# Encoder layer: windowed attention with sinks, then gated Fourier mixing

A Trainium2 kernel in Tile, and a series of changes to it. Each change is traced through the code, then its result is given.

The kernel walks five chunks of 512 tokens: each chunk is normalised, projected to K and V, and then run through eight head pairs of windowed attention, with the projections and the output product woven between score blocks. Operands are split into high and low F32R parts, and `matmul3` sums three products in PSUM. In the attention loop, iteration n issues the scores of two new blocks while the two old blocks are transposed, split by `parts` and multiplied with V. `spt` tiles hold most scores, and tag `bank` supplies the other PSUM tiles of the loop. Tile orders data through semaphores; `seq` and `pe` add compile-time order on ACT, DVE and PE, and `fourier_phase` then does the mixing, gating and final norm.

## The inputs

The reference program's inputs, by name, type and shape:

~~~text
x_prompt: float32 [1, 2048, 1024]
x_sample: float32 [1, 512, 1024]
rel_bias: float32 [32, 16]
attn_norm: float32 [1, 1024]
attn_w_in: float32 [1, 1024, 2560]
attn_w_out: float32 [1, 1024, 1024]
attn_sink: float32 [1, 16]
fourier_norm: float32 [1, 1024]
fourier_w_gate: float32 [1, 1024, 1024]
fourier_w_out: float32 [1, 1024, 1024]
final_norm: float32 [1024]
~~~

## The kernel

This version passes the check below. Parts that the changes do not touch are left out, as marked.

~~~python
import math
from collections import namedtuple
from contextlib import ExitStack
import concourse.bass as bass
from concourse import mybir
from concourse.masks import make_identity
from concourse._compat import with_exitstack
F32 = mybir.dt.float32
F32R = mybir.dt.float32r
BF16 = mybir.dt.bfloat16
I32 = mybir.dt.int32
AF = mybir.ActivationFunctionType
ALU = mybir.AluOpType
PSUM = bass.MemoryType.PSUM
ISSUE = mybir.DependencyInfo(mybir.DependencyClass.NoSync, mybir.DependencyReason.DATA)
DRAM = bass.MemoryType.DRAM
P = 128
D = 1024
SEQ = 2048
DEC = 512
T = SEQ + DEC
KD = D // P
NH = 16
HD = 64
EPS = 1e-6
WARM = 12
BIG = 1.0e30
LINE = 512
LATE = (8, 9)
AGAIN = (0, 10, 11, 12)
CH = 512
CHUNKS = [(2048, SEQ, T), (0, 0, SEQ), (512, 0, SEQ), (1024, 0, SEQ), (1536, 0, SEQ)]
def f32(ap):
    return ap.bitcast(F32)
@with_exitstack
def encoder(
    ctx, tc, x, xT, w_in, w_out, rel_bias, sink, g0, onehot, w_gate, w_fout, g1, gf, chan, tabs, mirror, y_prompt, y_sample
):
    nc = tc.nc
    PE, ACT, DVE, POOL, SP = nc.tensor, nc.scalar, nc.vector, nc.gpsimd, nc.sync
    cpool = ctx.enter_context(tc.tile_pool(name="cpool", bufs=1))
    main = ctx.enter_context(tc.tile_pool(name="main", bufs=1))
    xp = ctx.enter_context(tc.tile_pool(name="xp", bufs=1))
    wstack = ctx.enter_context(ExitStack())
    wp = wstack.enter_context(tc.tile_pool(name="wp", bufs=1, side="right"))
    dram = ctx.enter_context(tc.tile_pool(name="dram", bufs=1, space=DRAM))
    psum = ctx.enter_context(tc.tile_pool(name="psum", bufs=5, space=PSUM))
    ident = cpool.tile([P, P], F32, name="ident")
    make_identity(nc, ident)
    mhalf = cpool.tile([P, 8], F32, name="mhalf")
    POOL.memset(mhalf, -0.5)
    g0s = cpool.tile([P, KD], F32, name="g0s")
    ACT.dma_start(g0s, g0.rearrange("(k p) -> p k", p=P))
    x1d = dram.tile([T, D], F32, name="x1d")
    s2d = [dram.tile([n, D], F32, name=f"s2d{i}") for i, n in enumerate((SEQ, DEC))]
    odd = dram.tile([3, 2, P, D], F32, name="odd")
    gsd = dram.tile([4, P, D], F32, name="gsd")
    wsd = [dram.tile([P, 2, D], F32R, name=f"wsd{i}") for i in range(28)]
    evd = dram.tile([3, 2, P, D], F32, name="evd")
    sumd = [[dram.tile([P, 2, 512], F32, name=f"sumd{r}_{k}") for k in range(4)] for r in range(2)]
    b21d = [dram.tile([P, 2, 512], F32R, name=f"b21d{k}") for k in range(4)]
    fbd = [dram.tile([P, 2, 512], F32R, name=f"fbd{k}") for k in range(KD)]
    ftd = {w: [dram.tile([P, 2, 512], F32R, name=f"f{w}d{k}") for k in range(4)] for w in ("T1", "T2", "T3", "N4")}
    god = {k1: [dram.tile([P, D], F32, name=f"god{k1}_{i}") for i in range(2)] for k1 in (7, 3, 5)}
    def bank(name):
        return psum.tile([P, 512], F32, tag="bank", name=name)
    def xtile(shape, dtype, name):
        return xp.tile(shape, dtype, align_bytes=LINE, tag="x", bufs=4, name=name)
    def htile(shape, dtype, name):
        return main.tile(shape, dtype, align_bytes=LINE, tag="hT", bufs=8, name=name)
    def inv_rms(ss, n, name, place=lambda ins: None):
        inv = main.tile([P, 8], F32, tag="inv", bufs=2, name=name)
        place(DVE.tensor_scalar(inv[:, :n], ss[:, :n], 1.0 / D, EPS, ALU.mult, ALU.add))
        POOL.tensor_tensor(inv[:, :n], inv[:, :n], mhalf[:, :n], ALU.pow)
        return inv
    def matmul3(out, a, b, start, stop, more=False):
        for i, j in ((0, 0), (0, 1), (1, 0)):
            pe(PE.matmul(out, a[i], b[j], start=start and i + j == 0, stop=stop and i == 1, skip_group_check=more))
    def fetch_w(n, name, late=None):
        w32 = stage[late is not None or n > 19 or n in (6, 7, 18, 19)](f"w32{name}")
        load = SP.dma_start(w32, w_in[n] if n < 20 else w_out[(n - 20) // 4, (n - 20) % 4])
        if late:
            after(load, late)
        last_fetch[0] = load
        return w32
    def load_w(c, n, name, lo_engine=None, late=None, w32=None):
        w = wp.tile([P, 2, D], F32R, align_bytes=LINE, tag="w", bufs=4, name=f"w{name}")
        if c == 1 and n in AGAIN:
            w32 = xtile([P, D], F32, f"w32{name}")
            SP.dma_start(w32, w_in[n])
            ACT.copy(w[:, 0], w32)
            DVE.tensor_tensor(w[:, 1], w32, f32(w[:, 0]), ALU.subtract)
            POOL.dma_start(f32(wsd[n]), f32(w))
            return w[:, 0], w[:, 1]
        if c:
            SP.dma_start(f32(w), f32(wsd[n]))
            return w[:, 0], w[:, 1]
        if w32 is None:
            w32 = fetch_w(n, name, late)
        ACT.copy(w[:, 0], w32)
        if lo_engine is None:
            for i in range(4):
                cs = slice(i * 256, i * 256 + 256)
                POOL.tensor_tensor(w[:, 1, cs], w32[:, cs], f32(w[:, 0, cs]), ALU.subtract)
        else:
            lo_engine.tensor_tensor(w[:, 1], w32, f32(w[:, 0]), ALU.subtract)
        if late or n not in LATE + AGAIN:
            (SP if lo_engine else POOL).dma_start(f32(wsd[n]), f32(w))
        return w[:, 0], w[:, 1]
    stage, res_tile, ready, chain, last_fetch = [], [], {}, {}, [None]
    def after(ins, anchor):
        if anchor is not None:
            tc.add_manual_dep(ins.ins, anchor.ins.name, ISSUE, reason="issue order")
    def seq(engine, ins):
        after(ins, chain.get(engine))
        chain[engine] = ins
        return ins
    def pe(ins):
        return seq(PE, ins) if PE in chain else ins
    def attention_phase():
        with ExitStack() as es:
            ap = es.enter_context(tc.tile_pool(name="attn", bufs=1))
            spsum = es.enter_context(tc.tile_pool(name="spsum", bufs=1, space=PSUM))
            stage.append(lambda name: wp.tile([P, D], F32, align_bytes=LINE, tag="uT", bufs=8, name=name))
            stage.append(lambda name: xtile([P, D], F32, name))
            def stats(c):
                tok, lo_t, hi_t = CHUNKS[c]
                nt = min(640, hi_t - tok) // P
                ss = main.tile([P, 8], F32, tag="ss", bufs=2, name=f"ss{c}")
                xs = []
                def one(i):
                    if i:
                        sq = ACT.activation(xs[i - 1], xs[i - 1], AF.Square, accum_out=ss[:, i - 1 : i])
                        if c > 1:
                            seq(ACT, sq)
                        else:
                            after(sq, last_exp[0])
                    if i < nt:
                        xs.append(xtile([P, D], F32, f"xs{c}_{i}"))
                        after(SP.dma_start(xs[i], x[tok + i * P : tok + (i + 1) * P, :]), last_exp[0])
# ... lines 141 to 143 left out
            def spread(c, inv, place=None):
                tok, lo_t, hi_t = CHUNKS[c]
                nt = min(640, hi_t - tok) // P
                if c:
                    invb = ap.tile([P, 640], F32, tag="invb", name=f"invb{c}")
                else:
                    invb = main.tile([P, 512], F32, tag="xr", bufs=3, name=f"invb{c}")
                for i0 in range(0, nt, 4):
                    m = min(4, nt - i0)
                    ps = bank(f"ib{c}_{i0}") if place is None else place
                    for i in range(m):
                        PE.transpose(ps[:, i * P : (i + 1) * P], inv[:, i0 + i : i0 + i + 1].to_broadcast([P, P]), ident)
                    ACT.copy(invb[:, i0 * P : (i0 + m) * P], ps[:, : m * P])
                return invb
            def make_h(c, invb, between={}):
                tok, lo_t, hi_t = CHUNKS[c]
                n = min(640, hi_t - tok)
                hs, halo = [], []
                for k in range(KD):
                    if invb is None:
                        if k % 2 == 0:
                            xk2 = wp.tile([P, 2, CH], F32, align_bytes=LINE, tag="uT", bufs=8, name=f"xk{c}_{k}")
                        xk = xk2[:, k % 2]
                    else:
                        xk = xtile([P, D], F32, f"xk{c}_{k}")[:, :640]
                    SP.dma_start(xk[:, :n], xT[k * P : (k + 1) * P, tok : tok + n])
                    if invb is not None:
                        last_mul[0] = POOL.tensor_tensor(xk[:, :n], xk[:, :n], invb[:, :n], ALU.mult)
                        after(last_mul[0], last_evac[0])
                    h = main.tile([P, 2, CH], F32R, align_bytes=LINE, tag="hT", bufs=8, name=f"h{c}_{k}")
                    gk = g0s[:, k : k + 1]
                    hi = ACT.activation(h[:, 0, :], xk[:, :CH], AF.Copy, scale=gk)
                    lo = DVE.scalar_tensor_tensor(h[:, 1, :], xk[:, :CH], gk, f32(h[:, 0, :]), ALU.mult, ALU.subtract)
                    after(hi, last_u[0])
                    after(lo, last_u[1])
                    hs.append((h[:, 0], h[:, 1]))
                    if k in between:
                        between[k]()
                    if n > CH:
                        if k % 4 == 0:
                            hl = ap.tile([P, 4, 2, P], F32R, align_bytes=LINE, tag="qab", bufs=2, name=f"hl{c}_{k}")
                        ACT.activation(hl[:, k % 4, 0], xk[:, CH:], AF.Copy, scale=gk)
                        DVE.scalar_tensor_tensor(
                            hl[:, k % 4, 1], xk[:, CH:], gk, f32(hl[:, k % 4, 0]), ALU.mult, ALU.subtract
                        )
                        halo.append((hl[:, k % 4, 0], hl[:, k % 4, 1]))
                return hs, halo
            idle = ap.tile([P, 512], BF16, tag="s", bufs=2, name="idle")
            DVE.memset(idle, 0.0)
            ps = bank("idle")
            for i in range(WARM):
                PE.matmul(ps, idle[:, :P], idle, start=True, stop=True)
            last_u = [None, None]
            wk = wp.tile([P, 2, D], F32R, align_bytes=LINE, tag="w", bufs=4, name="wk0_0")
            wk32 = stage[0]("w32k0_0")
            def half(i):
                cs = slice(i * 512, i * 512 + 512)
                (SP, ACT)[i].dma_start(wk32[:, cs], w_in[8, :, cs])
                return lambda: (
                    tc.keep_in_program_order(ACT.copy(wk[:, 0, cs], wk32[:, cs])),
                    DVE.tensor_tensor(wk[:, 1, cs], wk32[:, cs], f32(wk[:, 0, cs]), ALU.subtract),
                )
            halves = [half(i) for i in range(2)]
            halves[0]()
            early = [(wk[:, 0], wk[:, 1])]
            hs, halo = make_h(0, None, {0: halves[1], 3: lambda: early.append(load_w(0, 9, "k0_1", DVE))})
            def bias_rows():
                rowd = dram.tile([NH, 512], F32, name="rowd")
                rb = ap.tile([33, NH], F32, tag="tmp", bufs=2, name="rb")
                DVE.memset(rb[32:33], 1.0)
                SP.dma_start(rb[:32], rel_bias)
                oh = ap.tile([33, 512], F32, tag="s", bufs=2, name="oh")
                SP.dma_start(oh, onehot)
                bp = bank("bp")
                PE.matmul(bp[:NH], rb, oh, start=True, stop=True)
                brow = ap.tile([NH, 512], F32, tag="tmp", bufs=2, name="brow")
                DVE.tensor_copy(brow, bp[:NH])
                POOL.dma_start(rowd, brow)
                sk = ap.tile([P, NH], F32, tag="sk", name="sk")
                SP.dma_start(sk, bass.AP(sink.tensor, sink.offset, [[0, P], [1, NH]]))
                DVE.tensor_scalar(sk, sk, -1.0, None, ALU.mult)
                return rowd, sk
            spt = []
            for i in range(3):
                spt.append(spsum.tile([P, 512], F32, name=f"spt{i}"))
            def zeros(s):
                for cs in (slice(0, 2), slice(386, 388)):
                    DVE.memset(s[:, cs], 0.0)
            kall = ap.tile([P, 4, 2, 768], F32R, align_bytes=LINE, name="kwin")
# ... lines 233 to 239 left out
            def kv_proj(c, hs, halo, norms=None, early=None):
# ... lines 241 to 248 left out
                def evac_k(t, ps, n, wc):
                    ps = scaled(ps, invb, f"k{t}")
                    for j in range(2):
                        kw = kwin[2 * t + j]
                        sp = ps[j * 64 : j * 64 + 64, :n]
                        cs = slice(wc, wc + n)
                        for rows in (slice(0, 64), slice(64, 128)):
                            ACT.copy(kw[rows, 0, cs], sp)
                            DVE.tensor_tensor(kw[rows, 1, cs], sp, f32(kw[rows, 0, cs]), ALU.subtract)
                wk = early or [load_w(c, 8 + t, f"k{c}_{t}", DVE) for t in range(2)]
                def wslice(w, k, c0, n):
                    hi, lo = w[k // 4]
                    ks = slice((k % 4) * 256 + c0, (k % 4) * 256 + c0 + n)
                    return hi[:, ks], lo[:, ks]
                def cols(h, c0, n):
                    return h[0][:, c0 : c0 + n], h[1][:, c0 : c0 + n]
                kps = [spt[1 + t][:, :n] for t in range(2)]
                for k in range(KD):
                    for t in range(2):
                        matmul3(kps[t], wslice(wk, k, t * P, P), cols(hs[k], own0, n), k == 0, k == KD - 1)
                if halo:
                    ps = bank(f"kh{c}")[:, :256]
                    for k in range(KD):
                        matmul3(ps, halo[k], wslice(wk, k, 0, 256), k == 0, k == KD - 1)
                    kh = ap.tile([P, 256], F32, tag="tmp", bufs=2, name=f"kh{c}")
                    ACT.copy(kh, ps)
                wv = []
                if norms is not None:
                    wv.append(load_w(c, 10, f"v{c}_0", DVE))
                    inv = norms()
# ... lines 279 to 285 left out
                for i0 in range(0, len(blocks), 4):
# ... lines 287 to 293 left out
                    for i, (src, c0, b) in enumerate(group):
                        v = ap.tile([P, 4, 2, HD], F32R, align_bytes=LINE, tag="v", bufs=6, name=f"v{c}_{b}")
                        vp = ps[i].rearrange("p (g d) -> p g d", g=4)
                        sc = 0.5
                        if inv is not None:
                            sc = ap.tile([P, 1], F32, tag="vsc", bufs=2, name=f"vsc{c}_{b}")
# ... lines 300 to 303 left out
                if norms is not None:
                    for t in range(2):
                        evac_k(t, kps[t], n, own0 + P)
                if halo:
                    pt = bank(f"kht{c}")[:, :256]
                    for t in range(2):
                        PE.transpose(pt[:, t * P : t * P + P], kh[:, t * P : t * P + P], ident)
                        evac_k(t, pt[:, t * P : t * P + P], P, CH + P)
                for t in range(3):
                    zeros(spt[t])
                return invb
            def qg_proj(c, p, hs, res, invb=None):
                steps = []
                st = {}
                def fetch():
                    for which, n in (("q", p), ("g", 12 + p)):
                        st["w32" + which] = fetch_w(n, f"{which}{c}_{p}")
                def load():
                    for which, n in (("q", p), ("g", 12 + p)):
                        st[which] = load_w(c, n, f"{which}{c}_{p}", None if p else DVE, w32=st.get("w32" + which))
                def mm(which, k):
                    if k == 0:
                        st["ps" + which] = bank(f"{which}p{c}_{p}")
                    ks = slice(k * P, (k + 1) * P)
                    w = st[which]
                    matmul3(st["ps" + which], (w[0][:, ks], w[1][:, ks]), hs[k], k == 0, k == KD - 1)
                def evac_q():
                    ps = scaled(st["psq"], invb, f"q{p}")
                    qab = ap.tile([P, 2, CH], F32R, align_bytes=LINE, tag="qab", bufs=2, name=f"qab{c}_{p}")
                    seq(ACT, ACT.activation(qab[:, 0], ps, AF.Copy, scale=-0.125))
                    lo = DVE.scalar_tensor_tensor(qab[:, 1], ps, -0.125, f32(qab[:, 0]), ALU.mult, ALU.subtract)
                    seq(DVE, lo)
                    res["q"] = qab
                def evac_g():
                    ps = scaled(st["psg"], invb, f"g{p}")
                    th = ap.tile([P, CH], F32, tag="tmp", bufs=2, name=f"th{c}_{p}")
                    seq(ACT, ACT.activation(th, ps, AF.Tanh, scale=0.5))
                    s = ap.tile([P, CH], F32, tag="s", bufs=2, name=f"s{c}_{p}")
                    seq(DVE, DVE.scalar_tensor_tensor(s, th, 1.0, ps, ALU.add, ALU.mult))
                    res["s"] = s
                def one(which, evac, k):
                    mm(which, k)
                    if k == KD - 1:
                        if c == p == 0 and which == "g":
                            late.append(evac)
                        else:
                            evac()
                for which, evac in (("q", evac_q), ("g", evac_g)):
                    steps += [lambda which=which, evac=evac, k=k: one(which, evac, k) for k in range(KD)]
                return fetch, load, steps
            def attention(c, p, res, uTs):
# ... lines 355 to 357 left out
                def start(behind=None):
                    bt = ap.tile([P, 2, 386], F32, tag="bias", bufs=2, name=f"b{c}_{p}")
# ... lines 360 to 365 left out
                    uT = wp.tile([P, 2, CH], F32R, align_bytes=LINE, tag="uT", bufs=8, name=f"uT{c}_{p}")
                    uTs.append((uT[:, 0], uT[:, 1]))
                    st["uT"] = uT
                def sinks():
# ... lines 370 to 372 left out
                    if p:
                        seq(ACT, ends)
                def span(b):
                    gb = tok // P + b
                    k0 = 1 if tok + b * P == lo_t else 0
                    k1 = 2 if tok + (b + 1) * P == hi_t else 3
                    return gb, k0, k1
                def scores(b, banks):
                    gb, k0, k1 = span(b)
                    for i, (qp, kp) in enumerate(((0, 0), (0, 1), (1, 0))):
                        for j in range(2):
                            rows = slice(64 * j, 64 * j + 64)
                            pe(PE.matmul(
                                banks[j][:, 2 + k0 * P : 2 + k1 * P],
                                res["q"][rows, qp, b * P : (b + 1) * P],
                                kwin[g][rows, kp, b * P + k0 * P : b * P + k1 * P],
                                start=i == 0,
                                stop=i == 2,
                            ))
                    for j in range(2):
                        st["ps", b, j] = banks[j]
# ... lines 394 to 396 left out
                def biased(b, j):
                    e0, e1 = edges(b)
                    ps = st.pop(("ps", b, j))
                    s = st[b, j] = ap.tile([P, 388], F32, tag="S", bufs=5, name=f"S{c}_{p}_{b}_{j}")
                    seq(DVE, DVE.tensor_tensor_reduce(
                        out=s[:, e0:e1], in0=ps[:, 1 + e0 : 1 + e1], in1=st["bias"][:, j, 386 - e1 : 386 - e0][:, ::-1],
                        scale=1.0, scalar=3.0e38, op0=ALU.add, op1=ALU.min, accum_out=s[:, 386:387],
                    ))
                def exps(b, j):
                    e0, e1 = edges(b)
                    s = st[b, j]
                    last_exp[0] = seq(ACT, ACT.activation(
                        s[:, e0:e1], s[:, e0:e1], AF.Exp, bias=s[:, 386:387], scale=-1.0, accum_out=s[:, 387:388]
                    ))
                def divide(b, j):
# ... lines 412 to 415 left out
                    if j > b % 2:
                        seq(ACT, ACT.activation(s[:, ks], s[:, ks], AF.Copy, scale=den))
                    elif c:
                        seq(DVE, DVE.tensor_scalar(s[:, ks], s[:, ks], den, None, ALU.mult))
                    else:
                        seq(DVE, DVE.tensor_scalar(s[:, ks], s[:, ks], den, None, ALU.mult, ALU.add, accum_out=s[:, 386:387]))
                def transp(b):
                    gb, k0, k1 = span(b)
                    ss = [st.pop((b, j)) for j in range(2)]
                    if b % 2 == 0:
                        st["pts"] = ap.tile([P, 2, 2, 3, 2, P], F32R, align_bytes=LINE, tag="pt", bufs=1, name=f"pts{c}_{p}_{b}")
                    ps = st["pt", b] = [
                        bank(f"pt{c}_{p}_{b}_{h}")[:, :384].rearrange("p (k j q) -> p k j q", k=3, j=2) for h in range(2)
                    ]
                    for j in range(2):
                        for kb in range(k0, k1):
                            for h in range(2):
                                rows = slice(64 * h, 64 * h + 64)
                                pe(PE.transpose(
                                    ps[h][:, kb, j, :], ss[j][rows, 1 + kb * P : 1 + (kb + 1) * P], ident[rows, rows]
                                ))
                def parts(b):
                    gb, k0, k1 = span(b)
                    for h, ps in enumerate(st.pop(("pt", b))):
                        hi, lo = (st["pts"][:, i, b % 2, k0:k1, :, 64 * h : 64 * h + 64] for i in range(2))
                        seq(ACT, ACT.copy(hi, ps[:, k0:k1]))
                        seq(DVE, DVE.tensor_tensor(lo, ps[:, k0:k1], f32(hi), ALU.subtract))
                def av(b):
                    gb, k0, k1 = span(b)[0], span(b)[1], span(b + 1)[2]
                    pts = st.pop("pts")
                    out = st["av"] = bank(f"av{c}_{p}_{b}")
                    by_b = out.rearrange("p (b c) -> p b c", b=2)
                    todo = [(gb, slice(1, 4, 2), by_b), (gb + 1, slice(2, 5, 2), by_b)]
                    if k0 == 0:
                        todo.append((gb - 1, 0, out[:, :256]))
                    if k1 == 3:
                        todo.append((gb + 2, 5, out[:, 256:]))
                    for n, (kb, at, to) in enumerate(todo):
                        v = vblk[kb][:, g].rearrange("p a d -> p (a d)")
                        for part in range(2):
                            pt = pts[:, part].rearrange("p b k h q -> p (b k) (h q)")[:, at]
                            pe(PE.matmul(
                                to, v, pt, start=n == part == 0, stop=part == 1 and n in (1, len(todo) - 1),
                                skip_group_check=n > 1,
                            ))
                def out_evac(b):
                    ps = st.pop("av").rearrange("p (b h q) -> p b h q", b=2, h=2)
                    t2 = ap.tile([64, 2, 2, P], F32, tag="t2", bufs=1, name=f"t2{c}_{p}_{b}")
# ... lines 464 to 468 left out
                    else:
                        o, eng = ap.tile([P, 2, P], F32, tag="o", bufs=2, name=f"o{c}_{p}_{b}"), POOL
# ... lines 471 to 483 left out
            def out_proj(c, uTs):
                tok = CHUNKS[c][0]
                steps = []
                st = {}
                def mm(half, k, tiles):
                    if k == 0 and 3 in tiles:
                        st["ps"] = (spt if half == 0 else []) + [bank(f"op{c}_{half}_{i}") for i in range(3 * (1 - half), 4)]
                    if k % 2 == 0 and 3 in tiles:
                        st["w", k // 2] = load_w(c, 20 + half * 4 + k // 2, f"o{c}_{half}_{k}")
                    hi, lo = st["w", k // 2]
                    ws = slice((k % 2) * 512, (k % 2) * 512 + 512)
                    for i in tiles:
                        cs = slice(i * P, (i + 1) * P)
                        a = (uTs[k][0][:, cs], uTs[k][1][:, cs])
                        matmul3(st["ps"][i], a, (hi[:, ws], lo[:, ws]), k == 0, k == KD - 1)
                inner = c < len(CHUNKS) - 1
                load_q, store_q = SP if inner else POOL, POOL
                def residual(half, i, place=None):
                    if place is None:
                        place = main.tile([P, 512], F32, tag="xr", bufs=3, name=f"xr{c}_{half}_{i}")
# ... lines 504 to 508 left out
                def places():
                    t = ap.tile([P, 6, 512], F32, align_bytes=LINE, tag="pt", bufs=1, name=f"xrl{c}")
# ... lines 511 to 587 left out
            def store():
                while stores:
                    after(SP.dma_start(*stores.pop(0)), last_exp[0])
            late = []
            stores = []
            AT = (1, 4, 6, 9, 13, 17, 18, 20, 23, 26, 27, 32, 33)
            EXTRA = {c: dict(zip(AT, gate_sums(c - 1) + out_sums(c - 1))) for c in range(1, 5)}
            for steps in EXTRA.values():
                steps.update({i: store for i in (7, 12, 22, 30, 37)})
            def quarters(place, k):
                t = ready["B", k] = place([P, 2, 512], F32, f"w32B_{k}")
                for half, r in enumerate((2 * k, 2 * k + 1)):
                    after(SP.dma_start(t[:, half], w_gate[half, r // 2, :, (r % 2) * 512 : (r % 2) * 512 + 512]), last_exp[0])
            def ahead():
                def transform():
                    t = ready["table"] = ap.tile([P, 640], F32, tag="invb", name="chan32")[:, :512]
                    after(POOL.dma_start(t, chan[:, 0].rearrange("p a c -> p (a c)")), last_exp[0])
                def even_odd():
                    t = ready["chan"] = xtile([P, 2, 2, 256], F32R, "chan_sb")
                    src = ready["table"].rearrange("p (a n o) -> p o a n", a=2, o=2)
                    for kk in range(2):
                        for odd in range(2):
                            seq(ACT, ACT.activation(
                                t[:, kk, :, odd * P : (odd + 1) * P], src[:, odd], AF.Copy, scale=-1.0 if kk and odd else 1.0
                            ))
                def rows(i):
                    t = ready["x", i] = htile([P, D], F32, f"x1_{16 + i}")
                    after(SP.dma_start(t, x1d[SEQ + i * P : SEQ + (i + 1) * P, :]), last_exp[0])
# ... lines 616 to 628 left out
            AHEAD = ahead()
# ... lines 630 to 632 left out
            def first_norms():
                bias.extend(bias_rows())
                return [s() for s in stats(0)][-1]
            for c in range(len(CHUNKS)):
# ... lines 637 to 672 left out
                def extra(i):
# ... lines 674 to 684 left out
                        AHEAD[i]()
                    if c == 0 and i % 8 == 3 and 1 <= i // 8 < 3:
                        load_w(0, LATE[i // 8 - 1], f"late{i // 8}", late=last_exp[0])
                fourth = bank(f"s{c}")
                zeros(fourth)
                for n in range(17):
                    new = (at[n // 2], 2 * (n % 2)) if n < 16 else None
                    old = (at[(n - 1) // 2], 2 * ((n - 1) % 2)) if n else None
                    behind = None
                    if c == 0 and n in (8, 10):
                        fetches[n // 2 + 2]()
# ... lines 696 to 698 left out
                    if n % 2 and n // 2 + 2 < 8:
                        loads[n // 2 + 2]()
                    chain.setdefault(PE, None)
                    if new:
                        new[0].scores(new[1], spt[:2])
                    if old:
                        for b in range(2):
                            old[0].transp(old[1] + b)
                    if new:
                        for j in range(2):
                            new[0].biased(new[1], j)
                        new[0].scores(new[1] + 1, (spt[2], spt[0] if n else fourth))
                    if n == 15:
                        for j in range(2):
                            new[0].biased(new[1] + 1, j)
                    if old:
                        for b in range(2):
                            old[0].parts(old[1] + b)
                    if new:
                        for j in range(2):
                            new[0].exps(new[1], j)
                    if split and c:
                        split()
# ... lines 722 to 758 left out
    def fourier_phase(tail):
        with ExitStack() as es:
            fp = es.enter_context(tc.tile_pool(name="four", bufs=1, reuse_waits="tile"))
            psum2 = es.enter_context(tc.tile_pool(name="psum2", bufs=3, space=PSUM, reuse_waits="tile"))
            gb = fp.tile([P, D], F32, tag="gb", bufs=1, name="g1b")
            mir = fp.tile([P, 8], I32, name="mir")
            def left(shape, dtype, name):
                return fp.tile(shape, dtype, align_bytes=LINE, tag="L", bufs=20, name=name)
            def right(shape, dtype, name):
                return zp.tile(shape, dtype, align_bytes=LINE, tag="R", bufs=16, name=name)
            ch = ready["chan"]
            def zt(name):
                return right([P, D], F32, name)
            def split(t, src, lo_engine=DVE):
                ACT.copy(t[:, 0], src)
                for cs in (slice(0, 256), slice(256, 512)) if lo_engine is POOL else (slice(0, 512),):
                    lo_engine.tensor_tensor(t[:, 1, cs], src[:, cs], f32(t[:, 0, cs]), ALU.subtract)
                return t[:, 0], t[:, 1]
            def split_T(src, name, flip=False):
                out = []
                for hf in range(2):
# ... lines 780 to 783 left out
                    t = main.tile([P, 2, 512], F32R, align_bytes=LINE, tag="hT", bufs=8, name=f"tT{name}_{hf}")
# ... lines 785 to 793 left out
            def sumsq(src, name):
                ss = main.tile([P, 8], F32, tag="ss", bufs=2, name=f"ss{name}")
                junk = fp.tile([P, 512], F32, tag="c12", bufs=1, name=f"jk{name}").bitcast(BF16)
                ACT.activation(junk, src, AF.Square, accum_out=ss[:, 0:1])
                return inv_rms(ss, 1, f"inv{name}")
            class Pair:
# ... lines 800 to 806 left out
                def norms(self, i):
                    xt = self.x[i]
                    inv = sumsq(xt, f"b{self.ts[i]}")
                    DVE.scalar_tensor_tensor(xt, xt, inv[:, 0:1], gb, ALU.mult, ALU.mult)
                def turn(self, i, hf):
                    name = f"b{self.ts[i]}_{hf}"
                    ps = bank(f"tr{name}")
                    for k in range(4):
                        c0 = (k * 2 + hf) * P
                        PE.transpose(ps[:, k * P : (k + 1) * P], self.x[i][:, c0 : c0 + P], ident)
                    self.ps[i, hf] = ps
                    if (i, hf) != (1, 0):
                        self.A[i, hf] = self.own(ps, name)
                def own(self, src, name):
                    t = htile([P, 2, 512], F32R, f"tT{name}")
                    ACT.copy(t[:, 0], src)
# ... lines 823 to 828 left out
                def sums(self, i):
# ... lines 830 to 841 left out
                    DVE.tensor_tensor(out, a, b, op)
                def parts(self, i):
                    self.S[i] = split(left([P, 2, 512], F32R, f"S{i}_{self.n}"), self.F[i])
                def z(self, hf):
# ... lines 846 to 861 left out
                def z_odd_even(self):
                    t = self.ts[1]
                    self.zs[1] = zt(f"z{t}")
                    for g in range(4):
# ... lines 866 to 874 left out
                        out = self.zs[1][:, g * 256 : g * 256 + 256].rearrange("p (n o) -> p o n", o=2)
                        scale = 1.0 if t >= SEQ // P else 0.5
                        ACT.activation(out, v[:, 1], AF.Copy, scale=scale)
                        DVE.scalar_tensor_tensor(out, v[:, 0], scale, out, ALU.mult, ALU.add)
            def prod(out, a, b, ks, first):
                for k in ks:
                    cs = slice(k * P, (k + 1) * P)
                    matmul3(out, (a[0][:, cs], a[1][:, cs]), b[k], first and k == 0, k == 3, not first)
            b21 = []
# ... lines 884 to 889 left out
            def gates(pr, hooks):
                n, A, S = pr.n, pr.A, pr.S
                W = psum2.tile([P, 512], F32, tag="acc", name=f"W{n}")
                Z = psum2.tile([P, 512], F32, tag="acc", name=f"Z{n}")
                X = psum2.tile([P, 512], F32, tag="acc", name=f"X{n}")
# ... lines 895 to 897 left out
                def silu(c, i, half):
                    th = main.tile([P, 512], F32, tag="xr", bufs=3, name=f"gt{pr.ts[i]}_{half}")
# ... lines 900 to 921 left out
                c12 = fp.tile([P, 512], F32, tag="c12", bufs=1, name=f"c12_{n}")
# ... lines 923 to 945 left out
            wg = {w: [None] * 4 for w in ("B11", "T1", "T2", "B22", "T3", "N4")}
            def take(w32, k, place, *names):
                for w, half in sorted(zip(names, range(2))):
                    wg[w][k] = split(place([P, 2, 512], F32R, f"w{w}_{k}"), w32[:, half], POOL if w == "N4" else DVE)
# ... lines 950 to 954 left out
            def tt(out, a, b, op):
                DVE.tensor_tensor(out, a, b, op)
# ... lines 957 to 965 left out
            def x_tile(name):
                return xtile([P, D], F32, name)
# ... lines 968 to 970 left out
            def second(i):
                t = pairs[1].x[i] = htile([P, D], F32, f"x1_{pairs[1].ts[i]}")
                SP.dma_start(t, x1d[pairs[1].ts[i] * P : (pairs[1].ts[i] + 1) * P, :])
# ... lines 974 to 984 left out
                    w, k = split_steps[i - 1]
                    take(ready[w, k], k, left, *{"T": ("T2", "T1"), "B": ("B11", "B22")}[w])
            wstack.close()
            zp = es.enter_context(tc.tile_pool(name="zp", bufs=1, side="right", reuse_waits="tile"))
            def turns1(pr):
                pr.turn(1, 0)
                pr.turn(1, 1)
                pr.sums(1)
                pr.odd()
# ... lines 994 to 1000 left out
            def turns3(pr):
                pr.parts(4)
            def turns4(pr):
                pr.sums(3)
                pr.parts(3)
# ... lines 1006 to 1044 left out
            gfb = fp.tile([P, D], F32, tag="gb", bufs=1, name="gfb")
            SP.dma_start(gfb, bass.AP(gf.tensor, gf.offset, [[0, P], [1, D]]))
            def rows(ap, r):
                return bass.AP(ap.tensor, ap.offset + r[0] * D, [[r[1] * D, P], [1, D]])
            def table(name, tab, place):
                tb = place([P, 6, P], F32R, f"tb{name}")
                POOL.dma_start(tb.rearrange("p a c -> p (a c)"), tabs[tab])
                return tb
            def gated(name, r, place):
                s2 = place([P, D], F32, f"s2{name}_{r[0]}")
                src, off = (s2d[0], 0) if r[0] < SEQ else (s2d[1], SEQ)
# ... lines 1056 to 1061 left out
            def position_loads(name, tab, tiles):
                return [gated(name, r, xtile) for r in tiles], table(name, tab, left)
            def halves_of(name, gr, gs, hf):
                out = []
                for i, g in enumerate((gr, gs)):
                    if g is not None:
                        t = main.tile([P, 2, 512], F32R, align_bytes=LINE, tag="hT", bufs=8, name=f"g{name}_{hf}_{i}")
# ... lines 1069 to 1072 left out
                return out
            def position(name, tab, gr, gs, tiles, loads=None, parts=None, between=None):
                s2s, tb = loads or position_loads(name, tab, tiles)
                cs, sn, ns = [(tb[:, 2 * i], tb[:, 2 * i + 1]) for i in range(3)]
# ... lines 1077 to 1105 left out
            def out_rows(r):
                dst, off = (y_prompt, 0) if r[0] < SEQ else (y_sample, SEQ)
                return rows(dst, (r[0] - off, r[1]))
            def normed(x2, r):
                inv = sumsq(x2, f"f{r[0]}")
                DVE.scalar_tensor_tensor(x2, x2, inv[:, 0:1], gfb, ALU.mult, ALU.mult)
                SP.dma_start(out_rows(r), x2)
# ... lines 1113 to 1116 left out
            def finish(uT, r):
                r0 = r[0]
                x2 = residual(r)
                for half in range(2):
                    ps = psum2.tile([P, 512], F32, tag="acc", name=f"fo{r0}_{half}")
# ... lines 1122 to 1126 left out
            class Outs:
                def __init__(self, k1, us):
                    self.n, self.us, self.ps, self.A, self.F, self.S, self.x2 = k1, us, {}, {}, {}, {}, None
                def load(self):
                    self.x2 = [residual(r) for u, r in self.us]
                def turn(self, i, hf):
                    u, r = self.us[i]
                    ps = bank(f"tr{self.n}_{i}{hf}")
                    for k in range(4):
                        c0 = (hf * 4 + k) * P
                        PE.transpose(ps[:, k * P : (k + 1) * P], u[:, c0 : c0 + P], ident)
                    v = ps.rearrange("p (k q) -> p k q", k=4)
                    self.ps[i, hf] = v[:, :, ::-1] if r[2] is not None else v
                def own(self, i, hf):
                    t = htile([P, 2, 512], F32R, f"tT{self.n}_{i}{hf}")
                    hi, lo = (t[:, j].rearrange("p (k q) -> p k q", k=4) for j in range(2))
# ... lines 1143 to 1173 left out
                def products(self, hooks, last=False):
                    A, S, four = self.A, self.S, range(4)
                    (xa, xb), q = self.x2, (slice(0, 512), slice(512, 1024))
                    W = psum2.tile([P, 512], F32, tag="acc", name=f"Wo{self.n}")
                    Z = psum2.tile([P, 512], F32, tag="acc", name=f"Zo{self.n}")
                    def add(t, half, ps):
                        DVE.tensor_tensor(t[:, q[half]], t[:, q[half]], ps, ALU.add)
# ... lines 1181 to 1191 left out
                    X = psum2.tile([P, 512], F32, tag="acc", name=f"Xo{self.n}")
# ... lines 1193 to 1198 left out
                    if last:
                        ss = main.tile([P, 8], F32, tag="ss", bufs=2, name="ssl")
                        junk = fp.tile([P, 512], F32, tag="c12", bufs=1, name="jkl").bitcast(BF16)
                        ACT.activation(junk[:, :512], xb[:, q[1]], AF.Square, accum_out=ss[:, 1:2])
                    if last:
                        add(xb, 0, W)
                        W = bank(f"Vo{self.n}")
                    prod(W, A[1, 1], ft["N4"], four, last)
                    add(xb, 0, W)
                    if not last:
                        normed(xb, self.us[1][1])
                        return
                    ACT.activation(junk[:, :512], xb[:, q[0]], AF.Square, accum_out=ss[:, 0:1])
                    DVE.tensor_tensor(ss[:, 0:1], ss[:, 0:1], ss[:, 1:2], ALU.add)
                    inv = inv_rms(ss, 1, "invl")
                    for half in range(2):
                        hs = q[half]
                        DVE.scalar_tensor_tensor(xb[:, hs], xb[:, hs], inv[:, 0:1], gfb[:, hs], ALU.mult, ALU.mult)
                        (SP, ACT)[half].dma_start(out_rows(self.us[1][1])[:, hs], xb[:, hs])
            ft = {w: [] for w in ("T1", "T2", "T3", "N4")}
            def f_sums(w, place):
                for k in range(4):
                    t = place([P, 2, 512], F32R, f"f{w}_{k}")
# ... lines 1222 to 1227 left out
            pend = []
            def step(*positions):
                new = [t for p in positions for t in position(*p)]
                if pend:
# ... lines 1232 to 1265 left out
            def turn_first(i):
                u, r = first[i]
                pend.append((split_T(u, f"u{r[0]}", r[2] is not None), r))
# ... lines 1269 to 1290 left out
            G = {}
# ... lines 1292 to 1298 left out
            A, S = ALU.add, ALU.subtract
# ... lines 1300 to 1304 left out
            def emit(*ks):
                step(*((f"p{k1}", k1, *G[k1], pair(k1, 16, 0)) for k1 in ks))
# ... lines 1307 to 1396 left out
def constants():
# ... lines 1398 to 1402 left out
    onehot[32, ~inside] = BIG
    def parts(a):
        m, e = np.frexp(a)
        hi = np.ldexp(np.round(m * 4096.0) / 4096.0, e)
        return hi.astype(np.float32), (a - hi).astype(np.float32)
# ... lines 1408 to 1421 left out
def layout(x_prompt, x_sample, rel_bias, attn_norm, attn_w_in, attn_w_out, attn_sink,
# ... lines 1423 to 1427 left out
    def cols(a):
        return a.reshape(KD, P, -1, P).transpose(2, 1, 0, 3).reshape(-1, P, D)
    def wide(a):
        return a.reshape(2, 4, P, 256).transpose(0, 2, 1, 3).reshape(2, P, D)
    w_in = np.concatenate([cols(w[:, :1024]), wide(w[:, 1024:1280]), wide(w[:, 1280:1536]), cols(w[:, 1536:])], axis=0)
    def halves(a):
        return a.reshape(4, 2, P, 2, 512).transpose(3, 0, 2, 1, 4).reshape(2, 4, P, D)
    j = np.arange(256)
# ... lines 1436 to 1442 left out
_OUTS = [((SEQ, D), 'float32'), ((DEC, D), 'float32')]
def kernel(**inputs):
# ... lines 1445 to 1451 left out
    for name, a in layout(**{k: _np.asarray(v) for k, v in inputs.items()}).items():
        a = _np.ascontiguousarray(a)
        arrays[f"in_{name}_dram"] = a
        args.append(nc.dram_tensor(f"in_{name}_dram", a.shape, _mybir.dt.from_np(a.dtype), kind="ExternalInput").ap())
    for i, (shape, dtype) in enumerate(_OUTS):
        dt = _mybir.dt.from_np(_np.dtype(dtype))
        args.append(nc.dram_tensor(f"out_{i}_dram", shape, dt, kind="ExternalOutput").ap())
# ... lines 1459 to 1464 left out
~~~

## The check

Each version is built for the chip and then run in the instruction-level simulator with its race detector on. The run must end, and the outputs must be finite and agree with the reference within bounds. A version can fail by a data race (a PSUM bank conflict among them), a semaphore race, a deadlock, NaN or inf, wrong values, a read of memory that it has not written, or a refusal by the build. The simulator fills memory that was never written with NaN and refuses most reads of bytes that still belong to an earlier tile. Tile gives a tile its slot at its first write; tiles of one tag take their slots in the order in which the code first writes them, while other ready work may be reordered; a deadlock over slots is found when the kernel is built.

## Change 1, to the kernel above

~~~diff
--- before.py
+++ after.py
@@ -44,7 +44,8 @@
     wstack = ctx.enter_context(ExitStack())
     wp = wstack.enter_context(tc.tile_pool(name="wp", bufs=1, side="right"))
     dram = ctx.enter_context(tc.tile_pool(name="dram", bufs=1, space=DRAM))
-    psum = ctx.enter_context(tc.tile_pool(name="psum", bufs=5, space=PSUM))
+    pstack = ctx.enter_context(ExitStack())
+    banks = [pstack.enter_context(tc.tile_pool(name="psum", bufs=4, space=PSUM))]
     ident = cpool.tile([P, P], F32, name="ident")
     make_identity(nc, ident)
     mhalf = cpool.tile([P, 8], F32, name="mhalf")
@@ -63,7 +64,7 @@
     ftd = {w: [dram.tile([P, 2, 512], F32R, name=f"f{w}d{k}") for k in range(4)] for w in ("T1", "T2", "T3", "N4")}
     god = {k1: [dram.tile([P, D], F32, name=f"god{k1}_{i}") for i in range(2)] for k1 in (7, 3, 5)}
     def bank(name):
-        return psum.tile([P, 512], F32, tag="bank", name=name)
+        return banks[-1].tile([P, 512], F32, tag="bank", name=name)
     def xtile(shape, dtype, name):
         return xp.tile(shape, dtype, align_bytes=LINE, tag="x", bufs=4, name=name)
     def htile(shape, dtype, name):
@@ -224,7 +225,7 @@
                 DVE.tensor_scalar(sk, sk, -1.0, None, ALU.mult)
                 return rowd, sk
             spt = []
-            for i in range(3):
+            for i in range(4):
                 spt.append(spsum.tile([P, 512], F32, name=f"spt{i}"))
             def zeros(s):
                 for cs in (slice(0, 2), slice(386, 388)):
@@ -267,7 +268,7 @@
                     for t in range(2):
                         matmul3(kps[t], wslice(wk, k, t * P, P), cols(hs[k], own0, n), k == 0, k == KD - 1)
                 if halo:
-                    ps = bank(f"kh{c}")[:, :256]
+                    ps = spt[3][:, :256]
                     for k in range(KD):
                         matmul3(ps, halo[k], wslice(wk, k, 0, 256), k == 0, k == KD - 1)
                     kh = ap.tile([P, 256], F32, tag="tmp", bufs=2, name=f"kh{c}")
@@ -309,7 +310,7 @@
                     for t in range(2):
                         PE.transpose(pt[:, t * P : t * P + P], kh[:, t * P : t * P + P], ident)
                         evac_k(t, pt[:, t * P : t * P + P], P, CH + P)
-                for t in range(3):
+                for t in range(4):
                     zeros(spt[t])
                 return invb
             def qg_proj(c, p, hs, res, invb=None):
@@ -424,9 +425,10 @@
                     ss = [st.pop((b, j)) for j in range(2)]
                     if b % 2 == 0:
                         st["pts"] = ap.tile([P, 2, 2, 3, 2, P], F32R, align_bytes=LINE, tag="pt", bufs=1, name=f"pts{c}_{p}_{b}")
-                    ps = st["pt", b] = [
-                        bank(f"pt{c}_{p}_{b}_{h}")[:, :384].rearrange("p (k j q) -> p k j q", k=3, j=2) for h in range(2)
-                    ]
+                    ps = [bank(f"pt{c}_{p}_{b}_{h}")[:, :384] for h in range(2 - b % 2)]
+                    if b % 2:
+                        ps.append(spt[0][:, 2:386])
+                    ps = st["pt", b] = [t.rearrange("p (k j q) -> p k j q", k=3, j=2) for t in ps]
                     for j in range(2):
                         for kb in range(k0, k1):
                             for h in range(2):
@@ -487,7 +489,8 @@
                 st = {}
                 def mm(half, k, tiles):
                     if k == 0 and 3 in tiles:
-                        st["ps"] = (spt if half == 0 else []) + [bank(f"op{c}_{half}_{i}") for i in range(3 * (1 - half), 4)]
+                        own = [bank(f"op{c}_{half}_{i}") for i in range(3 if half else 1)]
+                        st["ps"] = own + spt[:1] if half else spt[1:] + own
                     if k % 2 == 0 and 3 in tiles:
                         st["w", k // 2] = load_w(c, 20 + half * 4 + k // 2, f"o{c}_{half}_{k}")
                     hi, lo = st["w", k // 2]
@@ -685,8 +688,6 @@
                         AHEAD[i]()
                     if c == 0 and i % 8 == 3 and 1 <= i // 8 < 3:
                         load_w(0, LATE[i // 8 - 1], f"late{i // 8}", late=last_exp[0])
-                fourth = bank(f"s{c}")
-                zeros(fourth)
                 for n in range(17):
                     new = (at[n // 2], 2 * (n % 2)) if n < 16 else None
                     old = (at[(n - 1) // 2], 2 * ((n - 1) % 2)) if n else None
@@ -702,12 +703,13 @@
                     if new:
                         new[0].scores(new[1], spt[:2])
                     if old:
-                        for b in range(2):
-                            old[0].transp(old[1] + b)
+                        old[0].transp(old[1])
                     if new:
                         for j in range(2):
                             new[0].biased(new[1], j)
-                        new[0].scores(new[1] + 1, (spt[2], spt[0] if n else fourth))
+                        new[0].scores(new[1] + 1, spt[2:])
+                    if old:
+                        old[0].transp(old[1] + 1)
                     if n == 15:
                         for j in range(2):
                             new[0].biased(new[1] + 1, j)
@@ -759,7 +761,7 @@
     def fourier_phase(tail):
         with ExitStack() as es:
             fp = es.enter_context(tc.tile_pool(name="four", bufs=1, reuse_waits="tile"))
-            psum2 = es.enter_context(tc.tile_pool(name="psum2", bufs=3, space=PSUM, reuse_waits="tile"))
+            psum2 = es.enter_context(tc.tile_pool(name="psum2", bufs=3, space=PSUM, side="right", reuse_waits="tile"))
             gb = fp.tile([P, D], F32, tag="gb", bufs=1, name="g1b")
             mir = fp.tile([P, 8], I32, name="mir")
             def left(shape, dtype, name):
@@ -985,6 +987,8 @@
                     w, k = split_steps[i - 1]
                     take(ready[w, k], k, left, *{"T": ("T2", "T1"), "B": ("B11", "B22")}[w])
             wstack.close()
+            pstack.close()
+            banks.append(es.enter_context(tc.tile_pool(name="psum3", bufs=5, space=PSUM, reuse_waits="tile")))
             zp = es.enter_context(tc.tile_pool(name="zp", bufs=1, side="right", reuse_waits="tile"))
             def turns1(pr):
                 pr.turn(1, 0)
~~~

The PSUM split becomes four shared banks plus a fourth `spt` tile, `spt[3]`, used for scores, halo and the output product, while `spt[0]` also takes some transposes, with a five-bank pool opened in `fourier_phase`. Two things are to be checked: whether each use of `spt[0]` and `spt[3]` leaves the edge columns `biased` reads at zero and overwrites no live data, and whether `psum`, `spsum`, `psum2` and `psum3` fit in the eight banks at every point.

`zeros` writes columns 0:2 and 386:388, and `scores` stays inside 2:386. Both `biased` calls on `spt[:2]` stand before `old[0].transp(old[1] + 1)`, which of the `spt` tiles writes only `spt[0]`, inside 2:386; `parts` reads that before the next iteration's scores. `ACT.copy(kh, ps)` empties `spt[3]` before the loop `for t in range(4)` clears the edge columns of all four tiles. `out_proj` overwrites full rows. Its half 0 takes `spt[1:]`, whose last scores are read at n == 15, and leaves `spt[0]` to the transposes of n == 16. Half 1 takes `spt[0]`; it replaces the single key `st["ps"]`, so half 0 is already issued, including the product of pair 7's last block that needs those transposes. The next `kv_proj` clears the edges again. The four slots of tag `bank` also suffice at n == 15, where `biased` of the last block precedes `parts`: even with tile 3 of half 0 open, the three `bank` tiles of the two `transp` calls fit, so block 1's `S` tiles are freed without waiting for `parts`.

A `[P, 512]` F32 tile is one bank. Attention holds 4 + 4 = 8, and `spsum` closes with its ExitStack. `psum2` then takes 3 on the right beside `psum`'s 4, making 7. After `pstack.close()`, `psum3` takes 5 on the left, making 8, and `banks[-1]` serves every later `bank` call.

Verdict: it passes the check.

Result: the version passed the check.

## Change 2, on top of change 1

~~~diff
--- before.py
+++ after.py
@@ -420,28 +420,37 @@
                         seq(DVE, DVE.tensor_scalar(s[:, ks], s[:, ks], den, None, ALU.mult))
                     else:
                         seq(DVE, DVE.tensor_scalar(s[:, ks], s[:, ks], den, None, ALU.mult, ALU.add, accum_out=s[:, 386:387]))
+                def units(b):
+                    k0, k1 = span(b)[1], span(b + 1)[2]
+                    return 2 * k0, 6 + 2 * k1
                 def transp(b):
-                    gb, k0, k1 = span(b)
-                    ss = [st.pop((b, j)) for j in range(2)]
-                    if b % 2 == 0:
-                        st["pts"] = ap.tile([P, 2, 2, 3, 2, P], F32R, align_bytes=LINE, tag="pt", bufs=1, name=f"pts{c}_{p}_{b}")
-                    ps = [bank(f"pt{c}_{p}_{b}_{h}")[:, :384] for h in range(2 - b % 2)]
-                    if b % 2:
-                        ps.append(spt[0][:, 2:386])
-                    ps = st["pt", b] = [t.rearrange("p (k j q) -> p k j q", k=3, j=2) for t in ps]
-                    for j in range(2):
-                        for kb in range(k0, k1):
-                            for h in range(2):
-                                rows = slice(64 * h, 64 * h + 64)
-                                pe(PE.transpose(
-                                    ps[h][:, kb, j, :], ss[j][rows, 1 + kb * P : 1 + (kb + 1) * P], ident[rows, rows]
-                                ))
+                    u0, u1 = units(b)
+                    ss = {(i, j): st.pop((b + i, j)) for i in range(2) for j in range(2)}
+                    st["pts"] = ap.tile([P, 2, 2, 3, 2, P], F32R, align_bytes=LINE, tag="pt", bufs=1, name=f"pts{c}_{p}_{b}")
+                    ps = st["pt"] = [bank(f"pt{c}_{p}_{b}_{h}") for h in range(3)]
+                    def one(u, h):
+                        i, kb, j = u // 6, u // 2 % 3, u % 2
+                        rows = slice(64 * h, 64 * h + 64)
+                        n = u - u0
+                        out = ps[h][:, n * 64 : n * 64 + 64] if n < 8 else ps[2][:, (n - 8) * P + 64 * h : (n - 8) * P + 64 * h + 64]
+                        pe(PE.transpose(out, ss[i, j][rows, 1 + kb * P : 1 + (kb + 1) * P], ident[rows, rows]))
+                    upper = list(range(u0, u1))
+                    for a, z in zip(upper, upper[8:] + upper[:8]):
+                        one(a, 0)
+                        one(z, 1)
                 def parts(b):
-                    gb, k0, k1 = span(b)
-                    for h, ps in enumerate(st.pop(("pt", b))):
-                        hi, lo = (st["pts"][:, i, b % 2, k0:k1, :, 64 * h : 64 * h + 64] for i in range(2))
-                        seq(ACT, ACT.copy(hi, ps[:, k0:k1]))
-                        seq(DVE, DVE.tensor_tensor(lo, ps[:, k0:k1], f32(hi), ALU.subtract))
+                    u0, u1 = units(b)
+                    ps = st.pop("pt")
+                    flat = st["pts"].rearrange("p a b k j q -> p a (b k j) q")
+                    for h in range(3):
+                        if h < 2:
+                            src = ps[h].rearrange("p (u q) -> p u q", u=8)
+                            hi, lo = (flat[:, i, u0 : u0 + 8, 64 * h : 64 * h + 64] for i in range(2))
+                        else:
+                            src = ps[2][:, : (u1 - u0 - 8) * P].rearrange("p (u q) -> p u q", q=P)
+                            hi, lo = (flat[:, i, u0 + 8 : u1] for i in range(2))
+                        seq(ACT, ACT.copy(hi, src))
+                        seq(DVE, DVE.tensor_tensor(lo, src, f32(hi), ALU.subtract))
                 def av(b):
                     gb, k0, k1 = span(b)[0], span(b)[1], span(b + 1)[2]
                     pts = st.pop("pts")
@@ -489,8 +498,8 @@
                 st = {}
                 def mm(half, k, tiles):
                     if k == 0 and 3 in tiles:
-                        own = [bank(f"op{c}_{half}_{i}") for i in range(3 if half else 1)]
-                        st["ps"] = own + spt[:1] if half else spt[1:] + own
+                        own = [bank(f"op{c}_{half}_{i}") for i in range(3 * half or 1)]
+                        st["ps"] = own + spt[3:] if half else spt[:3] + own
                     if k % 2 == 0 and 3 in tiles:
                         st["w", k // 2] = load_w(c, 20 + half * 4 + k // 2, f"o{c}_{half}_{k}")
                     hi, lo = st["w", k // 2]
@@ -708,14 +717,11 @@
                         for j in range(2):
                             new[0].biased(new[1], j)
                         new[0].scores(new[1] + 1, spt[2:])
-                    if old:
-                        old[0].transp(old[1] + 1)
                     if n == 15:
                         for j in range(2):
                             new[0].biased(new[1] + 1, j)
                     if old:
-                        for b in range(2):
-                            old[0].parts(old[1] + b)
+                        old[0].parts(old[1])
                     if new:
                         for j in range(2):
                             new[0].exps(new[1], j)
~~~

`transp` and `parts` now handle a pair of blocks at once, packing its transposes into three banks, and `out_proj` takes different `spt` tiles. Two things are to be checked: whether the unit numbering puts each transpose where `parts` and `av` expect it, without two row groups colliding in `ps[2]`, and whether the `spt` tiles and `bank` slots that `transp` and `out_proj` take are free in issue order.

In chunk 0's first pair k0 is 1, so `units(0)` gives u0 = 2 and u1 = 12, ten units. `flat` numbers slots as 6i + 2kb + j, matching `one` and the `(b k) (h q)` order in `av`, so placement is right. Eight units go to `ps[0]` or `ps[1]` by h; the last two share `ps[2]`, 64 columns per h.

`one(a, 0)` reads partitions 0-63 and `one(z, 1)` reads 64-127. z starts at `upper[8:]`, so the first two trips write `ps[2]` from the upper row group, at 64:128 and 192:256. After twelve more transposes, a reaches unit 10 and writes `ps[2]` columns 0:64 from the lower group. Both outputs cover all 128 partitions. Their link through `pe`'s `NoSync` chain carries no wait. The Trainium skill's page "PSUM — Partial Sum Buffer" says that different row tiles may not access one bank at the same time and that software must synchronise them. These two writes race.

The other place holds: a pair takes three `bank` slots, and `spt[0]` no longer carries transposes when `out_proj` takes `spt[:3]`.

Verdict: it fails with a data race.

Result: the version failed with a data race.

~~~text
PsumBankConflict: PSUM bank conflict (core 0): PE WRITE(pt0_0_0_2_647) and the earlier PE WRITE(pt0_0_0_2_647) both use PSUM bank 1, partitions 0-31, and nothing orders them: the earlier instruction is PE instruction #264 and engine PE is only synchronized with PE instructions through #233. PSUM collision: two Tensor Engine matmuls from different row tiles (stationary operands at SBUF partitions 64 and 0, tiling mode 64x128) write the same PSUM bank quadrant (partitions 0-127 and 0-127) without ordering. The PE array runs different row tiles of one tiling mode concurrently; on trn2 this is NRT error 1004 (PSUM_COLLISION) at 4 or more fp32 columns per matmul and silently wrong sums at 1-2 columns. Order the two with a semaphore wait, or put them on different banks. (neuron-cc's scheduler fences such pairs, in a pass concourse does not run; Tile serializes the accesses to each PSUM bank.)
[cut]
~~~

## Change 3, on top of change 1

~~~diff
--- before.py
+++ after.py
@@ -489,8 +489,8 @@
                 st = {}
                 def mm(half, k, tiles):
                     if k == 0 and 3 in tiles:
-                        own = [bank(f"op{c}_{half}_{i}") for i in range(3 if half else 1)]
-                        st["ps"] = own + spt[:1] if half else spt[1:] + own
+                        own = [bank(f"op{c}_{half}_{i}") for i in range(3 * half or 1)]
+                        st["ps"] = own + spt[3:] if half else spt[:3] + own
                     if k % 2 == 0 and 3 in tiles:
                         st["w", k // 2] = load_w(c, 20 + half * 4 + k // 2, f"o{c}_{half}_{k}")
                     hi, lo = st["w", k // 2]
@@ -708,14 +708,11 @@
                         for j in range(2):
                             new[0].biased(new[1], j)
                         new[0].scores(new[1] + 1, spt[2:])
-                    if old:
-                        old[0].transp(old[1] + 1)
                     if n == 15:
                         for j in range(2):
                             new[0].biased(new[1] + 1, j)
                     if old:
-                        for b in range(2):
-                            old[0].parts(old[1] + b)
+                        old[0].parts(old[1])
                     if new:
                         for j in range(2):
                             new[0].exps(new[1], j)
~~~

The main loop now calls `transp` and `parts` once per pair of blocks, and `out_proj` takes `spt[:3]` in its first half and `spt[3:]` in its second. Two things are to be checked: whether both block halves of `pts` are written before `av` reads them, and whether the `spt` tiles `out_proj` takes hold no data still needed.

`transp` and `parts` still handle one block: `parts` writes `st["pts"][:, i, b % 2, k0:k1, ...]`. The main loop now calls both only with `old[1]`, which is 0 or 2, so `b % 2` is always 0. In chunk 0's first pair k0 is 1 and k1 is 3, and the calls fill block index 0, k = 1 and 2. Nothing writes block index 1 of that `pts` tile.

`av(0)` flattens block and k as `(b k)`, giving six positions. Its first entry, `(gb, slice(1, 4, 2), by_b)`, takes positions 1 and 3. Position 1 is block 0, k = 1 and is written; position 3 is block 1, k = 0 and is not. The first matmul of `av` therefore streams memory that no instruction has filled, before any `out_proj` can use this pair's `uT`.

The other place is sound. The branch `if b % 2:` is never taken, so `spt[0]` no longer holds transposes, and the last scores in the four `spt` tiles are read by `biased` at n == 15. Then `spt[:3]` and later `spt[3:]` hold nothing needed. The unwritten half of `pts` decides.

Verdict: it reads memory that it has not written, or goes out of bounds.

Result: the version read memory that it had not written, or went out of bounds.

~~~text
RuntimeError: Attempt to read data for sbuf tensor pts0_0_0_644 (id: 73) accessed memory that's partially uninitialized
~~~
